# K and V projections computed token-major as one weight group, with K turned back to feature-major on the PE

A Trainium2 kernel in raw Bass, reviewed for correctness before it was run.

## The reference

~~~python
import math
import jax, jax.numpy as jnp
from jax import lax
import numpy as np
D_MODEL = 1024
BATCH = 1
SEQ = 256
DEPTH = 2
CHUNK = 64
WINDOW = 128
N_HEADS = 16
N_KV_HEADS = 4
HEAD_DIM = 64
GQA_GROUP = N_HEADS // N_KV_HEADS
ATTN_WIDTH = N_HEADS * HEAD_DIM
KV_WIDTH = N_KV_HEADS * HEAD_DIM
CONV_CH = 1024
CONV_WIDTH = 31
SC_CH = 1024
SC_WIDTH = 3
N_BRANCH = 3
FFN_HIDDEN = int(math.ceil(8 * D_MODEL / 3 / 256)) * 256
PLE_DIM = 256
N_BUCKETS = 32
MAX_DISTANCE = 128
EPS = 1e-6
NEG_INF = -1e30
IN_SPLITS = [ATTN_WIDTH, KV_WIDTH, KV_WIDTH, 2 * CONV_CH, SC_CH, SC_CH, SC_CH, N_BRANCH * D_MODEL]
IN_COLS = sum(IN_SPLITS)
kernel_name = "hybrid_gated_swa_conformer_shortconv_trunk"
def rmsnorm(x, g):
    x32 = x.astype(jnp.float32)
    y = x32 * lax.rsqrt(jnp.mean(x32 * x32, axis=-1, keepdims=True) + EPS)
    return (y * g.astype(jnp.float32)).astype(x.dtype)
def layernorm(x, g, b):
    x32 = x.astype(jnp.float32)
    mu = jnp.mean(x32, axis=-1, keepdims=True)
    var = jnp.mean(jnp.square(x32 - mu), axis=-1, keepdims=True)
    y = (x32 - mu) * lax.rsqrt(var + EPS)
    return (y * g.astype(jnp.float32) + b.astype(jnp.float32)).astype(x.dtype)
def t5_bucket(rel):
    half = N_BUCKETS // 2
    exact = half // 2
    ret = jnp.where(rel > 0, half, 0)
    n = jnp.abs(rel)
    large = exact + (jnp.log(jnp.maximum(n, 1).astype(jnp.float32) / exact)
                     / math.log(MAX_DISTANCE / exact) * (half - exact)).astype(jnp.int32)
    large = jnp.minimum(large, half - 1)
    return ret + jnp.where(n < exact, n, large)
def band_rel_bias(table):
    i = jnp.arange(CHUNK)[:, None]
    j = jnp.arange(2 * CHUNK)[None, :]
    rel = j - CHUNK - i
    bias = table[t5_bucket(rel)]
    bias = jnp.transpose(bias, (2, 0, 1)).astype(jnp.float32)
    return bias.reshape(N_KV_HEADS, GQA_GROUP, CHUNK, 2 * CHUNK)
def window_attention(q, k, v, sinks, bias):
    b, s, _ = q.shape
    nc = s // CHUNK
    q = q.reshape(b, nc, CHUNK, N_KV_HEADS, GQA_GROUP, HEAD_DIM)
    k = k.reshape(b, nc, CHUNK, N_KV_HEADS, HEAD_DIM)
    v = v.reshape(b, nc, CHUNK, N_KV_HEADS, HEAD_DIM)
    def band(t):
        prev = jnp.pad(t, ((0, 0), (1, 0), (0, 0), (0, 0), (0, 0)))[:, :-1]
        return jnp.concatenate([prev, t], axis=2)
    kb, vb = band(k), band(v)
    logits = jnp.einsum('bnigrd,bnjgd->bngrij', q, kb).astype(jnp.float32) * (HEAD_DIM ** -0.5)
    logits = logits + bias
    valid = (jnp.arange(nc)[:, None] > 0) | (jnp.arange(2 * CHUNK)[None, :] >= CHUNK)
    logits = jnp.where(valid[None, :, None, None, None, :], logits, NEG_INF)
    sink_col = jnp.broadcast_to(
        sinks.astype(jnp.float32).reshape(N_KV_HEADS, GQA_GROUP)[None, None, :, :, None, None],
        logits.shape[:-1] + (1,))
    probs = jax.nn.softmax(jnp.concatenate([logits, sink_col], axis=-1), axis=-1)[..., :-1]
    out = jnp.einsum('bngrij,bnjgd->bnigrd', probs.astype(vb.dtype), vb)
    return out.reshape(b, s, ATTN_WIDTH)
def causal_dwconv(x, w):
    kw, c = w.shape
    return lax.conv_general_dilated(
        x, w[:, None, :].astype(x.dtype), window_strides=(1,), padding=[(kw - 1, 0)],
        dimension_numbers=('NWC', 'WIO', 'NWC'), feature_group_count=c)
def setup_inputs(seed: int = 0) -> dict:
    key = jax.random.key(seed)
    ks = jax.random.split(key, 24)
    f32 = jnp.float32
    def nrm(k, shape, scale):
        return jax.random.normal(k, shape, f32) * scale
    def gain(k, shape):
        return 1.0 + 0.05 * jax.random.normal(k, shape, f32)
    L = DEPTH
    return {
        "x": jax.random.normal(ks[0], (BATCH, SEQ, D_MODEL), f32),
        "p": jax.random.normal(ks[1], (L, BATCH, SEQ, PLE_DIM), f32),
        "rel_table": nrm(ks[2], (N_BUCKETS, N_HEADS), 0.5),
        "norm_mix": gain(ks[3], (L, D_MODEL)),
        "w_in": nrm(ks[4], (L, D_MODEL, IN_COLS), D_MODEL ** -0.5),
        "attn_sinks": nrm(ks[5], (L, N_HEADS), 0.5),
        "w_attn_out": nrm(ks[6], (L, ATTN_WIDTH, D_MODEL), ATTN_WIDTH ** -0.5),
        "conv_dw": nrm(ks[7], (L, CONV_WIDTH, CONV_CH), CONV_WIDTH ** -0.5),
        "conv_dw_bias": nrm(ks[8], (L, CONV_CH), 0.02),
        "conv_ln_gain": gain(ks[9], (L, CONV_CH)),
        "conv_ln_bias": nrm(ks[10], (L, CONV_CH), 0.02),
        "w_conv_out": nrm(ks[11], (L, CONV_CH, D_MODEL), CONV_CH ** -0.5),
        "sc_conv": nrm(ks[12], (L, SC_WIDTH, SC_CH), SC_WIDTH ** -0.5),
        "w_sc_out": nrm(ks[13], (L, SC_CH, D_MODEL), SC_CH ** -0.5),
        "w_mix_out": nrm(ks[14], (L, D_MODEL, D_MODEL), D_MODEL ** -0.5),
        "norm_ffn": gain(ks[15], (L, D_MODEL)),
        "w_ffn_gate": nrm(ks[16], (L, D_MODEL, FFN_HIDDEN), D_MODEL ** -0.5),
        "w_ffn_up": nrm(ks[17], (L, D_MODEL, FFN_HIDDEN), D_MODEL ** -0.5),
        "w_ffn_down": nrm(ks[18], (L, FFN_HIDDEN, D_MODEL), FFN_HIDDEN ** -0.5),
        "w_ple": nrm(ks[19], (L, PLE_DIM, D_MODEL), PLE_DIM ** -0.5),
        "norm_ple": gain(ks[20], (L, D_MODEL)),
        "w_ple_gate": nrm(ks[21], (L, D_MODEL, D_MODEL), D_MODEL ** -0.5),
        "norm_final": gain(ks[22], (D_MODEL,)),
    }
def reference(x, p, rel_table, norm_mix, w_in, attn_sinks, w_attn_out, conv_dw, conv_dw_bias,
              conv_ln_gain, conv_ln_bias, w_conv_out, sc_conv, w_sc_out, w_mix_out, norm_ffn,
              w_ffn_gate, w_ffn_up, w_ffn_down, w_ple, norm_ple, w_ple_gate, norm_final):
    b, s, d = x.shape
    bias = band_rel_bias(rel_table)
    offs = np.cumsum(IN_SPLITS)[:-1].tolist()
    for i in range(DEPTH):
        h = rmsnorm(x, norm_mix[i])
        proj = h @ w_in[i]
        q, k, v, cglu, sc_b, sc_c, sc_h, gates = jnp.split(proj, offs, axis=-1)
        y_a = window_attention(q, k, v, attn_sinks[i], bias) @ w_attn_out[i]
        ca, cb = jnp.split(cglu, 2, axis=-1)
        c = ca * jax.nn.sigmoid(cb)
        c = causal_dwconv(c, conv_dw[i]) + conv_dw_bias[i]
        c = jax.nn.silu(layernorm(c, conv_ln_gain[i], conv_ln_bias[i]))
        y_b = c @ w_conv_out[i]
        y_c = (sc_b * causal_dwconv(sc_c * sc_h, sc_conv[i])) @ w_sc_out[i]
        g = jax.nn.sigmoid(gates.reshape(b, s, N_BRANCH, d))
        mix = g[:, :, 0] * y_a + g[:, :, 1] * y_b + g[:, :, 2] * y_c
        x = x + mix @ w_mix_out[i]
        h2 = rmsnorm(x, norm_ffn[i])
        x = x + (jax.nn.silu(h2 @ w_ffn_gate[i]) * (h2 @ w_ffn_up[i])) @ w_ffn_down[i]
        gate = jax.nn.sigmoid(rmsnorm(x, norm_ple[i]) @ w_ple_gate[i])
        x = x + (p[i] @ w_ple[i]) * gate
    return rmsnorm(x, norm_final)
_drawn_inputs = setup_inputs
def setup_inputs(seed=0):
    import zlib
    import numpy as np
    out = dict(_drawn_inputs(seed))
    spreads = {}
    factors = {'attn_sinks': 8.0, 'conv_dw_bias': 3.298, 'conv_ln_bias': 7.046, 'norm_ple': 5.539}
    for name, (base, spread) in spreads.items():
        noise = np.random.default_rng([zlib.crc32(name.encode()), seed]).standard_normal(out[name].shape)
        drawn = base * np.exp(spread * noise) if base else spread * noise
        out[name] = __import__('jax').numpy.asarray(drawn.astype(out[name].dtype))
    for name, factor in factors.items():
        out[name] = (out[name] * factor).astype(out[name].dtype)
    return out
~~~

## The kernel before

This version passed the check below.

Parts that the change does not touch are left out, as marked.

~~~python
from contextlib import ExitStack
import numpy as np
import concourse.bass as bass
from concourse import mybir
F32 = mybir.dt.float32
F32R = mybir.dt.float32r
ACT = mybir.ActivationFunctionType
ALU = mybir.AluOpType
AX_X = mybir.AxisListType.X
P = 128
D_MODEL = 1024
SEQ = 256
DEPTH = 2
CHUNK = 64
N_HEADS = 16
N_KV_HEADS = 4
HEAD_DIM = 64
CONV_WIDTH = 31
SC_WIDTH = 3
FFN_HIDDEN = 2816
PLE_DIM = 256
N_BUCKETS = 32
MAX_DISTANCE = 128
EPS = 1e-6
NEG_INF = -1e30
DT = D_MODEL // P
FT = FFN_HIDDEN // P
PT = PLE_DIM // P
QT = N_HEADS * HEAD_DIM // P
KT = N_KV_HEADS * HEAD_DIM // P
TB = SEQ // P
CPAD = CONV_WIDTH - 1
SPAD = SC_WIDTH - 1
BPC = 16
RING = 5
AHEAD = 4
BANKS = 4
FA = 12
FB = FT - FA
SECTIONS = [("cglu", 2 * DT, DT), ("qkv", 2 * KT + QT, DT), ("sc", 3 * DT, DT), ("attn_out", 2 * DT, DT),
# ... lines 41 to 49 left out
STRIPS, CHUNKS = _s, _b // BPC
assert STRIPS % BANKS == 0
USES = STRIPS // BANKS
G_MIX, G_FFN, G_PLE, CONV_B, LN_G, LN_B = (DT * i for i in range(6))
SC_W = 6 * DT
CONV_W = SC_W + SC_WIDTH * DT
G_NEXT = CONV_W + CONV_WIDTH * DT
NPRM = G_NEXT + DT
UNITS = 3
GA, GB = FA // 2, FB // 2
GROUPS = GA + GB
REL = 2 * SEQ // 2 + CHUNK
KEYS = P + CHUNK
POOL_CONV = (0, 3, 4, 5)
EARLY_CONV = (1, 2)
LATE_CONV = (6, 7)
POOL_ADDS = CONV_WIDTH - 1
POOL_STEPS = len(POOL_CONV) * POOL_ADDS
PRODUCTS = len(POOL_CONV) * CONV_WIDTH
PROD_RING = 4
CGLU_TAPS, QKV_TAPS, ATTN_TAPS = 5, 5, 6
CGLU_PRODUCTS, QKV_PRODUCTS, SC_PRODUCTS = 4, 4, 3
LATE_CHUNKS = 8
# ... lines 73 to 85 left out
CGLU_DONE, DVE_TAPS = _tap_order()
EARLY_TAPS = CONV_WIDTH * len(EARLY_CONV)
MEAN_AT = 5
AMID = 3
PLE_AHEAD = 6
WARM = 22
def build(nc, x, p, wstream, prm, gain, sink_rows, table, onehot, ident, out):
    ctx = ExitStack()
    with ctx:
        def sb(name, shape, dt=F32):
            return ctx.enter_context(nc.sbuf_tensor(name, shape, dt))
        def sem(name):
            return ctx.enter_context(nc.semaphore(name))
        psum = [ctx.enter_context(nc.psum_tensor(f"bank{i}", [P, 512], F32)) for i in range(8)]
# ... lines 100 to 111 left out
        rstd = sb("rstd", [P, SEQ])
        rstd_tok = sb("rstd_tok", [P, TB])
        y = xs[:, :, :].rearrange("p a b -> p (a b)").rearrange("p (b h f) -> p b h f", b=TB, h=2)
        gated = sb("gated", [P, 2, SEQ])
        prod = sb("prod", [P, 2, SEQ])
        part = hf[:, 2:4, :]
        gate_tok = [gated[:, :, :].rearrange("p a b -> p (a b)"), hf[:, 0:2, :].rearrange("p a b -> p (a b)")]
        late_gate_tok = lambda b: (v_tok, kk)[b][:, :, :].rearrange("p a b -> p (a b)")
        part_tok = [part.rearrange("p a b -> p (a b)"), prod[:, :, :].rearrange("p a b -> p (a b)")]
        ple_gates = [gated[:, 0, :], gated[:, 1, :], prod[:, 0, :], prod[:, 1, :]]
        cv = sb("cv", [P, DT, CPAD + SEQ])
        pacc = sb("pacc", [P, SEQ])
        cprod = sb("cprod", [P, PROD_RING, SEQ])
        cacc = {1: psum[5][:, 0:SEQ], 2: psum[5][:, SEQ:2 * SEQ], 6: psum[5][:, 0:SEQ], 7: psum[5][:, SEQ:2 * SEQ]}
        mu = sb("mu", [P, SEQ])
        squares = [cprod[:, t % PROD_RING, :] for t in range(DT)]
        z = sb("z", [P, 2, SPAD + SEQ])
        zacc = sb("zacc", [P, 2, SEQ])
        qm = sb("qm", [P, DT, SEQ])
        mix_tok = qm[:, :, :].rearrange("p a b -> p (a b)").rearrange("p (b f) -> p b f", b=TB)
        kk = sb("kk", [P, KT, SEQ])
        vv = part
        v_tok = sb("v_tok", [P, TB, KT * P])
        bias = sb("bias", [P, N_HEADS, KEYS])
        probs = sb("probs", [P, 2, 2, P + SEQ])
        probs_t = sb("probs_t", [P, 2, P + SEQ])
        smx = sb("smx", [P, 2, TB, 2])
        snm = sb("snm", [P, 2, TB, 2])
        ssk = sb("ssk", [P, 2, TB, 2])
        ssum = sb("ssum", [P, 2, TB, 2])
        sden = sb("sden", [P, 2, TB, 2])
        srec = sb("srec", [P, 2, TB, 2])
        p_in = zacc
        prms = sb("prms", [P, DEPTH, NPRM])
        gain0 = sb("gain0", [P, DT])
        sinks = sb("sinks", [P, DEPTH, QT * 2 * TB])
        tab = sb("tab", [N_BUCKETS, N_HEADS])
        hot = cprod[0:N_BUCKETS, 0:2, :].rearrange("p a b -> p (a b)")[:, 0:REL]
        rel_bias = zacc[0:N_HEADS, :, :].rearrange("p a b -> p (a b)")[:, 0:REL]
        idt = sb("idt", [P, P])
        eps = sb("eps", [P, 1])
        unused = sb("unused", [P, 1])
        ones = sb("ones", [P, P])
        rel_dram = nc.dram_tensor("rel_bias_by_distance", (N_HEADS, REL), F32, kind="Internal").ap()
        rel_rows = nc.dram_tensor("rel_bias_rows", (N_HEADS, P, REL), F32, kind="Internal").ap()
# ... lines 157 to 172 left out
        half_low = sem("half_low")
        gain_in = sem("gain_in")
        uhi_ready = sem("uhi_ready")
        ulo_ready = sem("ulo_ready")
        gate_done = sem("gate_done")
        gate_scaled = sem("gate_scaled")
        hi_ready = sem("hi_ready")
        lo_ready = sem("lo_ready")
        strip_done = sem("strip_done")
        bank_read = [sem(f"bank_read{i}") for i in range(BANKS)]
        sq0_ready = sem("sq0_ready")
        sq0_added = sem("sq0_added")
        sq_ready = sem("sq_ready")
        sqsum_step = sem("sqsum_step")
        sqsum_ready = sem("sqsum_ready")
        ms_ready = sem("ms_ready")
        std_ready = sem("std_ready")
        rstd_ready = sem("rstd_ready")
        hf_ready = sem("hf_ready")
        hhi_ready = sem("hhi_ready")
        hlo_ready = sem("hlo_ready")
        vt_done = sem("vt_done")
        vtok_ready = sem("vtok_ready")
        s_done = sem("s_done")
        s_added = sem("s_added")
        snm_ready = sem("snm_ready")
        sm_ready = sem("sm_ready")
        exp_done = sem("exp_done")
        den_ready = sem("den_ready")
        rec_ready = sem("rec_ready")
        pt_done = sem("pt_done")
        pt_copied = sem("pt_copied")
        pv_done = sem("pv_done")
        probs_scaled = sem("probs_scaled")
        attn_hi = sem("attn_hi")
        attn_lo = sem("attn_lo")
        zacc_step = sem("zacc_step")
        sc_hi = sem("sc_hi")
        sc_lo = sem("sc_lo")
        conv_step = sem("conv_step")
        prod_ready = sem("prod_ready")
        pool_step = sem("pool_step")
        cmean_done = sem("cmean_done")
# ... lines 216 to 247 left out
        def wait_read(eng, L, s, bank):
            eng.wait_ge(bank_read[bank], L * USES + s // BANKS + 2)
        def ffn_reads(name, g):
            return 2 if name == "ffn_a" or g < GB - 2 else 3 if g == GB - 2 else 1
        def wait_product(eng, L, name, g, b):
            eng.wait_ge(bank_read[2 * (g % 2) + b],
                        L * USES + S0[name] // BANKS + 1 + 2 * (g // 2) + ffn_reads(name, g))
        def f32(ap):
# ... lines 256 to 279 left out
        def _(pe):
            def mm3(L, bank, blk, hi, lo, first, last):
# ... lines 282 to 286 left out
                return nc.tensor.matmul(o, wl, hi, start=False, stop=last, skip_group_check=True)
            def strip(L, s, blk, src, ktiles, ds=0, dc=0, ready=None, amid=None, half=False):
                hi, lo, t0 = src
                bank = s % BANKS
                pe.wait_ge(bank_read[bank], L * USES + ds + s // BANKS + 1)
                for k in range(ktiles):
                    if half and k == 0:
# ... lines 294 to 300 left out
                    mm = mm3(L, bank, blk + k, hi[:, t0 + k, :], lo[:, t0 + k, :], k == 0, k == ktiles - 1)
                mm.then_inc(strip_done, 1)
            def tok_group(L, s, c, src, bank, use, ready=None, amid=None, mid=None):
                hi, lo, t0 = src
                for half in range(2):
                    slot = slot_of(L, c + half)
                    pe.wait_ge(lo_ready, L * CHUNKS + c + half + 1)
                    for b in range(TB):
                        rows, o = slice(b * P, (b + 1) * P), psum[bank + b][:, :]
                        if half == 0:
                            pe.wait_ge(bank_read[bank + b], use)
                        for k in range(DT // 2):
                            kt = half * DT // 2 + k
# ... lines 314 to 319 left out
                            mm = nc.tensor.matmul(o, lo[:, t0 + kt, rows], wh, start=False, stop=kt == DT - 1,
                                                  skip_group_check=True)
                        mm.then_inc(strip_done, 1)
                        if amid is not None and half == b == 0:
                            amid()
                    if mid is not None and half == 0:
                        mid()
            def strips_late(L, s, blk, src, ktiles, n, early, ready, amid, amid_at):
                hi, lo, t0 = src
                waited = -1
                for part in (range(early), range(early, ktiles)):
                    for e in range(n):
                        bank = (s + e) % BANKS
                        if part.start == 0:
                            pe.wait_ge(bank_read[bank], L * USES + (s + e) // BANKS + 1)
                            if e == amid_at:
                                amid()
# ... lines 337 to 344 left out
                        if part.stop == ktiles:
                            mm.then_inc(strip_done, 1)
            h_src = (h_hi, h_lo, 0)
            u_src = (act_hi, act_lo, 0)
            def unscaled_ready(uq):
                return lambda k: pe.wait_ge(ulo_ready, uq * DT + k + 1)
            def scaled_ready(q):
                return lambda k: pe.wait_ge(hlo_ready, q // 3 * DT + k + 1)
            def mean_square(q):
                if q == 0:
                    pe.wait_ge(sqsum_ready, 1)
                else:
                    pe.wait_ge(sqsum_step, q * (DT - 1))
                nc.tensor.matmul(psum[4][:, 0:SEQ], ones[:, :], sqsum[:, :], start=True, stop=True).then_inc(ms_ready, 1)
            pe.wait_ge(consts_set, 1)
            for _ in range(WARM):
                nc.tensor.matmul(psum[7][:, 0:P], ones[:, :], ones[:, :], start=True, stop=True)
            pe.wait_ge(tab_in, 32)
            nc.tensor.matmul(psum[5][0:N_HEADS, 0:REL], tab[:, :], hot, start=True, stop=True).then_inc(rel_made, 1)
            pe.wait_ge(idt_in, 16)
            strip(0, 0, 0, u_src, DT, ready=unscaled_ready(0), half=True)
            for L in range(DEPTH):
                for s in range(1, 2 * DT):
                    if s == 2:
                        mean_square(L * 3)
                    strip(L, s, DT * s, u_src if s < 2 * UNITS else h_src, DT,
                          ready=scaled_ready(L * 3) if s == 2 * UNITS else None)
                for s in range(2 * KT + QT):
                    strip(L, S0["qkv"] + s, BPC * C0["qkv"] + DT * s, h_src, DT)
                def v_transpose():
                    for b in range(TB):
                        for t in range(KT):
                            if b == 0:
                                wait_read(pe, L, S0["qkv"] + KT + t, (S0["qkv"] + KT + t) % BANKS)
                            mm = nc.tensor.transpose(psum[6][:, b * KT * P + t * P:b * KT * P + (t + 1) * P],
                                                     vv[:, t, b * P:(b + 1) * P], idt[:, :])
                    mm.then_inc(vt_done, 1)
                def scores(t):
                    s = S0["qkv"] + 2 * KT + t
                    wait_read(pe, L, s, s % BANKS)
                    for e in range(2):
                        rows = slice(e * HEAD_DIM, (e + 1) * HEAD_DIM)
                        if t > 0:
                            pe.wait_ge(s_added, L * 2 * QT + 2 * (t - 1) + e + 1)
                        nc.tensor.matmul(psum[4 + e][:, 0:P], qm[rows, t, 0:P], kk[rows, t // 4, 0:P],
                                         start=True, stop=True)
                        nc.tensor.matmul(psum[4 + e][:, P:P + KEYS], qm[rows, t, P:SEQ], kk[rows, t // 4, CHUNK:SEQ],
                                         start=True, stop=True).then_inc(s_done, 1)
                def probs_transpose(t):
                    for e in range(2):
                        pe.wait_ge(probs_scaled, L * 2 * QT + 2 * t + e + 1)
                        if e == 0 and t > 0:
                            pe.wait_ge(attn_lo, L * QT + t)
                        if e == 0 and t == 0:
                            pe.wait_ge(vtok_ready, L + 1)
                        for c in range(3):
                            mm = nc.tensor.transpose(psum[6 + e][:, c * P:(c + 1) * P],
                                                     probs[:, t % 2, e, c * P:(c + 1) * P], idt[:, :])
                        mm.then_inc(pt_done, 1)
                def weigh_values(t):
                    g = 2 * (t // 4)
                    pe.wait_ge(pt_copied, L * 2 * QT + 2 * t + 2)
                    pe.wait_ge(vtok_ready, L + 1)
                    for b in range(TB):
                        for e in range(2):
                            rows, v = slice(e * HEAD_DIM, (e + 1) * HEAD_DIM), slice((g + e) * HEAD_DIM, (g + e + 1) * HEAD_DIM)
                            mm = nc.tensor.matmul(psum[6][rows, b * P:SEQ], v_tok[:, b, v], probs_t[:, e, b * SEQ:SEQ + b * P],
                                                  start=b == 0, stop=b == 1, skip_group_check=True)
                    mm.then_inc(pv_done, 1)
                v_transpose()
                pe.wait_ge(conv_step, L * len(DVE_TAPS) + EARLY_TAPS)
                for j in range(C0["attn_out"] - C0["sc"]):
                    if 0 <= j - 2 < QT:
                        weigh_values(j - 2)
                    if j < QT:
                        scores(j)
                    strip(L, S0["sc"] + 2 * j, BPC * (C0["sc"] + j), h_src, DT)
                    strip(L, S0["sc"] + 2 * j + 1, BPC * (C0["sc"] + j) + DT, h_src, DT,
                          amid=(lambda: probs_transpose(j - 1)) if 0 <= j - 1 < QT else None)
                def branch(name, src, ready=None, js=range(4), amid=None, mid=None, order=(0, 1, 2, 3)):
                    for i in js:
                        s, n = S0[name] + 4 * i, order[i]
                        tok_group(L, s, C0[name] + 2 * i, src if n % 2 else h_src, 2 * (i % 2),
                                  L * USES + (S0[name] + 8 * (i // 2)) // BANKS + 1, ready=ready if n == 1 else None,
                                  amid=amid if i == 3 else None, mid=mid.get(i) if mid else None)
                def turn_mix(f):
                    if f > 0:
                        pe.wait_ge(mix_lo, L * 4 + 2)
                    for b in range(TB):
                        pe.wait_ge(mix_ready, L * 4 + 2 * f + b + 1)
                        for e in range(4):
                            t = 4 * f + e
                            mm = nc.tensor.transpose(psum[6 + e // 2][:, e % 2 * SEQ + b * P:e % 2 * SEQ + (b + 1) * P],
                                                     mix_tok[:, b, t * P:(t + 1) * P], idt[:, :])
                    mm.then_inc(mix_turned, 1)
                def tiles_ready(sm, base):
                    return lambda k: pe.wait_ge(sm, base + k + 1)
# ... lines 442 to 444 left out
                pe.wait_ge(csum_step, L * 2 * (DT - 1) + DT - 1)
                nc.tensor.matmul(psum[4][:, 0:SEQ], ones[:, :], sqsum[:, :], start=True, stop=True).then_inc(cmean_done, 1)
                branch("sc_out", sc_src, js=range(3, 4))
                def variance():
                    pe.wait_ge(csum_step, L * 2 * (DT - 1) + 2 * (DT - 1))
                    nc.tensor.matmul(psum[4][:, 0:SEQ], ones[:, :], sqsum[:, :], start=True, stop=True).then_inc(cvar_done, 1)
                branch("conv_out", (act_hi, act_lo, 0), tiles_ready(conv_lo, L * DT), order=(0, 2, 1, 3),
                       mid={0: variance, 3: lambda: turn_mix(0)})
# ... lines 453 to 458 left out
                def turn_ffn(n):
# ... lines 460 to 462 left out
                    for b in range(TB):
                        wait_product(pe, L, name, g, b)
                        for e in range(2):
                            mm = nc.tensor.transpose(psum[6 + n % 2][:, e * SEQ + b * P:e * SEQ + (b + 1) * P],
                                                     prod[:, b, e * P:(e + 1) * P], idt[:, :])
                    mm.then_inc(ffn_turned, 1)
                def mean_square_tokens(q):
                    pe.wait_ge(sqsum_step, q * (DT - 1))
                    for b in range(TB):
                        rows = slice(b * P, (b + 1) * P)
                        mm = nc.tensor.matmul(psum[4][:, b:b + 1], sqsum[:, rows], ones[:, 0:1], start=True, stop=True)
                    mm.then_inc(ms_ready, 1)
                def ffn_stage(name, n0, n):
                    for g in range(n):
# ... lines 477 to 500 left out
            def transpose_x(t):
                pe.wait_ge(xg_ready, t + 1)
                for b in range(TB):
                    mm = nc.tensor.transpose(psum[4 + 2 * b + t // 4][:, t % 4 * P:(t % 4 + 1) * P],
                                             qm[:, t, b * P:(b + 1) * P], idt[:, :])
                mm.then_inc(xt_done, 1)
            for t in range(DT - 1):
                transpose_x(t)
# ... lines 509 to 511 left out
            for b in range(TB):
# ... lines 513 to 515 left out
                mm = nc.tensor.matmul(psum[0][:, b:b + 1], squares[DT - 1][:, rows], ones[:, 0:1], start=False, stop=True)
            mm.then_inc(ms_ready, 1)
            transpose_x(DT - 1)
        @block.scalar
        def _(act):
            act.dma_start(gain0[:, :], gain).then_inc(gain_in, 16)
            act.dma_start(tab[:, :], table).then_inc(tab_in, 16)
            act.dma_start(hot, onehot).then_inc(tab_in, 16)
            act.dma_start(idt[:, :], ident).then_inc(idt_in, 16)
            act.dma_start(sinks[:, :, :], sink_rows).then_inc(sinks_in, 16)
            def copy(o, i, **kw):
                return nc.scalar.activation(o, i, ACT.Identity, **kw)
            def round_chunk(L, n):
                slot = slot_of(L, n)
                act.wait_ge(raw_loaded[slot], ((L * CHUNKS + n) // RING + 1) * 16)
                copy(w_hi[:, slot, :], w_raw[:, slot, :]).then_inc(hi_ready, 1)
            def load_root_table():
                nc.scalar.activation(unused[:, :], eps[:, :], ACT.Sqrt)
# ... lines 534 to 540 left out
            def round_h(q):
                for t in range(DT):
                    act.wait_ge(hf_ready, q // 3 * DT + t + 1)
                    copy(h_hi[:, t, :], hf[:, t % 4, :]).then_inc(hhi_ready, 1)
            act.wait_ge(consts_set, 2)
            load_root_table()
            act.wait_ge(gain_in, 16)
            def first_tiles(k):
                half = slice(k * BPC * P // 2, (k + 1) * BPC * P // 2)
                act.wait_ge(x_in[k], 16)
                for t in range(k * DT // 2, (k + 1) * DT // 2):
                    copy(act_hi[:, t, :], xs[:, t, :], scale=gain0[:, t:t + 1]).then_inc(uhi_ready, 1)
                act.wait_ge(raw_loaded[0] if k else half_loaded, 16)
                copy(w_hi[:, 0, half], w_raw[:, 0, half]).then_inc(hi_ready if k else half_ready, 1)
            first_tiles(0)
            nc.scalar.activation(qm[:, 0:DT // 2, :], xs[:, 0:DT // 2, :], ACT.Square).then_inc(sq0_ready, 1)
            first_tiles(1)
            act.wait_ge(rel_made, 1)
            copy(rel_bias, psum[5][0:N_HEADS, 0:REL]).then_inc(rel_copied, 1)
            nc.scalar.activation(qm[:, DT // 2:DT, :], xs[:, DT // 2:DT, :], ACT.Square).then_inc(sq0_ready, 1)
            round_chunk(0, 1)
            round_chunk(0, 2)
            act.wait_ge(prm_in, 16)
            for L in range(DEPTH):
# ... lines 565 to 567 left out
                def activate(u, s, func, partner, ds=0):
                    bank = s % BANKS
                    act.wait_ge(strip_done, L * STRIPS + 4 * ds + s + 1)
                    if partner is not None:
                        act.wait_ge(bank_read[partner % BANKS], L * USES + ds + partner // BANKS + 2)
                    nc.scalar.activation(gated[:, u % 2, :], psum[bank][:, 0:SEQ], func).then_inc(bank_read[bank], 1)
                made = [0]
                def added(n):
# ... lines 576 to 585 left out
                        w = CONV_W + t * CONV_WIDTH + k
                        copy(cprod[:, n % PROD_RING, :], cv[:, t, k:k + SEQ], scale=prms[:, L, w:w + 1],
                             **(dict(bias=prms[:, L, CONV_B + t:CONV_B + t + 1]) if k == 0 else {})).then_inc(prod_ready, 1)
                        made[0] = n + 1
                def raw_activate(u, s, func):
                    wait_read(act, L, s, s % BANKS)
                    nc.scalar.activation(gated[:, u % 2, :], gated[:, u % 2, :], func).then_inc(gate_done, 1)
                root(L * 3)
                raw_activate(0, 0, ACT.Sigmoid)
                round_h(L * 3)
                round_chunk(L, AHEAD - 1)
                for t in range(DT):
                    if t >= UNITS:
                        activate(t, 2 * t, ACT.Sigmoid, 2 * (t - 2) + 1)
                    elif t > 0:
                        raw_activate(t, 2 * t, ACT.Sigmoid)
                    if t > 0:
                        after_chunk(t - 1)
                        conv_products(CGLU_PRODUCTS * t)
                before_qkv = CGLU_PRODUCTS * (DT - 1)
                before_sc = before_qkv + QKV_PRODUCTS * (KT + QT // 2)
                for s in range(2 * KT + QT):
                    g = S0["qkv"] + s
                    wait_strip(act, L, g)
                    dst = kk[:, s, :] if s < KT else vv[:, s - KT, :] if s < 2 * KT else qm[:, s - 2 * KT, :]
                    copy(dst, psum[g % BANKS][:, 0:SEQ], scale=1.0 if s < 2 * KT else HEAD_DIM ** -0.5
                         ).then_inc(bank_read[g % BANKS], 1)
                    if s % 2:
                        after_chunk(C0["qkv"] + s // 2 - 1)
                        conv_products(before_qkv + QKV_PRODUCTS * (s // 2 + 1))
                nc.scalar.activation(unused[:, :], eps[:, :], ACT.Exp)
                act.wait_ge(vt_done, L + 1)
                copy(v_tok[:, :, :], psum[6][:, 0:TB * KT * P].rearrange("p (b f) -> p b f", b=TB)).then_inc(vtok_ready, 1)
                def exponentials(t):
                    r = t % 2
                    act.wait_ge(sm_ready, L * QT + t + 1)
                    nc.scalar.activation(sden[:, r, :, :], ssk[:, r, :, :], ACT.Exp)
                    for e in range(2):
                        for b in range(TB):
                            cols = slice(0, P) if b == 0 else slice(P + CHUNK, P + SEQ)
                            last = nc.scalar.activation(probs[:, r, e, cols], probs[:, r, e, cols], ACT.Exp,
                                                        bias=snm[:, r, b, e:e + 1], accum_out=ssum[:, r, b, e:e + 1])
                        last.then_inc(exp_done, 1)
                def copy_probs(t):
                    for e in range(2):
                        act.wait_ge(pt_done, L * 2 * QT + 2 * t + e + 1)
                        if t > 0:
                            act.wait_ge(pv_done, L * QT + t)
                        copy(probs_t[:, e, :], psum[6 + e][:, 0:P + SEQ]).then_inc(pt_copied, 1)
                def round_attn(t):
                    act.wait_ge(pv_done, L * QT + t + 1)
                    copy(act_hi[:, t, :], psum[6][:, 0:SEQ]).then_inc(attn_hi, 1)
                def round_sc(t):
                    g = S0["sc"] + 3 * t + 2
                    wait_read(act, L, g, g % BANKS)
                    copy(act_hi[:, DT + t, :], prod[:, t % 2, :]).then_inc(sc_hi, 1)
                for j in range(C0["attn_out"] - C0["sc"]):
                    if 0 <= j - 2 < QT:
# ... lines 644 to 661 left out
                def branch_gates(name, j):
# ... lines 663 to 665 left out
                    for b in range(TB):
# ... lines 667 to 671 left out
                        else:
                            act.wait_ge(bank_read[2 + b], L * USES + s // BANKS + 1)
                        nc.scalar.activation(gate_tok[b], psum[b][:, :], ACT.Sigmoid).then_inc(bank_read[b], 2)
                def late_gates():
                    for b in range(TB):
                        wait_strip(act, L, S0["conv_out"] + 6 + b)
                        nc.scalar.activation(late_gate_tok(b), psum[2 + b][:, :], ACT.Sigmoid).then_inc(bank_read[2 + b], 2)
                def round_mix(f):
                    act.wait_ge(mix_turned, L * 2 + f + 1)
                    for e in range(2):
                        t = DT + 4 * f + 2 * e
                        copy(act_hi[:, t:t + 2, :].rearrange("p a b -> p (a b)"), psum[6 + e][:, :]).then_inc(mix_hi, 1)
                def dev_squares(t):
                    act.wait_ge(dev_ready, L * DT + t + 1)
# ... lines 686 to 693 left out
                def round_conv(t):
                    act.wait_ge(csilu_ready, L * DT + t + 1)
                    copy(act_hi[:, t, :], cv[:, t, CPAD:]).then_inc(conv_hi, 1)
                def late_products(n):
                    conv_products(before_attn + -(-(PRODUCTS - before_attn) * min(n, LATE_CHUNKS) // LATE_CHUNKS))
# ... lines 699 to 702 left out
                for j in range(DT):
                    after_chunk(C0["sc_out"] + j - 1)
                    if j == MEAN_AT + 1:
                        act.wait_ge(cmean_done, L + 1)
                        copy(mu[:, :], psum[4][:, 0:SEQ]).then_inc(mu_ready, 1)
                        for t in range(DT // 2):
                            dev_squares(t)
# ... lines 710 to 731 left out
                def strip_added(name):
                    return lambda t: wait_read(act, L, S0[name] + t, (S0[name] + t) % BANKS)
                def unscaled_high(t, col, dst=act_hi):
                    copy(dst[:, t, :], xs[:, t, :], scale=prms[:, L, col + t:col + t + 1]).then_inc(uhi_ready, 1)
                after_chunk(C0["mix_out"] - 1)
                round_mix(1)
# ... lines 738 to 752 left out
                def round_ffn(n):
                    act.wait_ge(ffn_turned, L * GROUPS + n + 1)
                    t = 2 * (n if n < GA else n - GA)
                    copy(act_hi[:, t:t + 2, :].rearrange("p a b -> p (a b)"), psum[6 + n % 2][:, :]).then_inc(ffn_hi, 1)
                def ffn_gates(name, n0, n):
                    for g in range(n):
# ... lines 759 to 764 left out
                        for b in range(TB):
# ... lines 766 to 772 left out
                            nc.scalar.activation(gated[:, b, :], psum[2 * (g % 2) + b][:, 0:SEQ], ACT.Silu,
                                                 scale=rstd_tok[:, b:b + 1]).then_inc(silu_done, 1)
                ffn_gates("ffn_a", 0, GA)
                after_chunk(C0["down_a"] - 1)
# ... lines 777 to 780 left out
                act.wait_ge(p_loaded, (L + 1) * 16)
                copy(act_hi[:, FA:FA + PT, :], p_in[:, :, :]).then_inc(p_hi, 1)
                after_chunk(C0["down_b"] - 1)
                round_ffn(GROUPS - 1)
# ... lines 785 to 799 left out
                for t in range(DT):
                    s = S0["ple"] + t
                    wait_strip(act, L, s)
                    copy(qm[:, t, :], psum[s % BANKS][:, 0:SEQ]).then_inc(bank_read[s % BANKS], 1)
                    if t == PLE_AHEAD - 1:
                        root(L * 3 + 2)
                after_chunk(C0["down_b"] + DT * FB // BPC - 1)
                after_chunk(C0["ple"])
                def next_high(t):
                    if L < DEPTH - 1:
                        unscaled_high(t, G_NEXT)
                    else:
                        copy(qm[:, t, :], xs[:, t, :], scale=prms[:, L, G_NEXT + t:G_NEXT + t + 1]).then_inc(xg_ready, 1)
                for t in range(DT):
                    s = S0["ple_gate"] + t
# ... lines 815 to 837 left out
        def _(dve):
# ... lines 839 to 899 left out
            for L in range(DEPTH):
# ... lines 901 to 1109 left out
                def add_strip(name, t):
                    s = S0[name] + t
                    wait_strip(dve, L, s)
                    nc.vector.tensor_tensor(xs[:, t, :], psum[s % BANKS][:, 0:SEQ], xs[:, t, :],
                                            ALU.add).then_inc(bank_read[s % BANKS], 1)
                def ffn_gain(t):
                    return prms[:, L, G_FFN + t:G_FFN + t + 1]
# ... lines 1117 to 1135 left out
                def ffn_products(name, n0, n):
                    for g in range(n):
# ... lines 1138 to 1143 left out
                        for b in range(TB):
# ... lines 1145 to 1148 left out
                            nc.vector.scalar_tensor_tensor(out=prod[:, b, :], in0=psum[bank][:, SEQ:2 * SEQ],
                                                           scalar=rstd_tok[:, b:b + 1], in1=gated[:, b, :],
                                                           op0=ALU.mult, op1=ALU.mult
                                                           ).then_inc(bank_read[bank], ffn_reads(name, g))
                ffn_products("ffn_a", 0, GA)
                after_chunk(C0["down_a"] - 1)
# ... lines 1155 to 1182 left out
                def scale_gate(t):
                    s = S0["ple_gate"] + t
                    wait_strip(dve, L, s)
                    nc.vector.tensor_tensor(ple_gates[t % 4], psum[s % BANKS][:, 0:SEQ], rstd[:, :],
                                            ALU.mult).then_inc(bank_read[s % BANKS], 1)
                def add_product(t):
                    dve.wait_ge(ple_prod, L * DT + t + 1)
                    nc.vector.tensor_tensor(xs[:, t, :], xs[:, t, :], qm[:, t, :], ALU.add).then_inc(ple_added, 1)
                def next_gain(t):
                    return prms[:, L, G_NEXT + t:G_NEXT + t + 1]
# ... lines 1193 to 1195 left out
                for t in range(DT):
# ... lines 1197 to 1201 left out
                    dve.wait_ge(ple_gated, L * DT + t + 1)
                    nc.vector.tensor_tensor(qm[:, t, :], qm[:, t, :], ple_gates[t % 4], ALU.mult).then_inc(ple_prod, 1)
                    if t == 3:
                        after_chunk(C0["ple_gate"])
# ... lines 1206 to 1293 left out
    return np.concatenate([np.arange(h * HEAD_DIM, (h + 1) * HEAD_DIM) for h in _head_order()])
def _weight_stream(a):
    win = a["w_in"]
    off = np.cumsum([0, 1024, 256, 256, 1024, 1024, 1024, 1024, 1024, 1024, 1024, 1024])
    q, k, v, ca, cb, scb, scc, sch, g0, g1, g2 = [(win, int(o)) for o in off[:11]]
    head_cols = _feature_order()
    chunks = []
    for l in range(DEPTH):
        def cols(mat, m):
            arr, o = mat
            return arr[l][:, o + m * P:o + (m + 1) * P]
        def rows(name):
            return (a[name], 0)
        def side(mat, m, n=4):
            arr, o = mat
            w = arr[l][:, o + m * P:o + (m + n) * P]
            return w.reshape(-1, P, n, P).transpose(0, 2, 1, 3).reshape(-1, P, P)
        w_attn = (a["w_attn_out"][:, head_cols, :], 0)
        strips = []
        for t in range(DT):
            strips += [cols(cb, t), cols(ca, t)]
        strips += [cols(k, t) for t in range(KT)] + [cols(v, t) for t in range(KT)]
        strips += [win[l][:, head_cols[t * P:(t + 1) * P]] for t in range(QT)]
        for t in range(DT):
            strips += [cols(scc, t), cols(sch, t), cols(scb, t)]
        for g, w in ((g0, w_attn), (g2, rows("w_sc_out")), (g1, rows("w_conv_out"))):
            strips += [side(g, 0), side(w, 0), side(g, 4), side(w, 4)] if g is not g1 else [side(g, 0), side(g, 4), side(w, 0), side(w, 4)]
        strips += [cols(rows("w_mix_out"), t) for t in range(DT)]
        for lo, hi in ((0, FA), (FA, FT)):
            for t in range(lo, hi, 2):
                gate, up = (side(rows(n), t, 2).reshape(DT, 2, P, P) for n in ("w_ffn_gate", "w_ffn_up"))
                strips.append(np.concatenate([gate, up], axis=1))
            strips += [a["w_ffn_down"][l][lo * P:hi * P, t * P:(t + 1) * P] for t in range(DT)]
        strips += [cols(rows("w_ple"), t) for t in range(DT)]
        strips += [cols(rows("w_ple_gate"), t) for t in range(DT)]
        blocks = np.concatenate([s.reshape(-1, P, P) for s in strips])
        chunks.append(blocks.reshape(CHUNKS, BPC, P, P).transpose(0, 2, 1, 3).reshape(CHUNKS, P, BPC * P))
    return np.concatenate(chunks)
def _tiles(v):
    return np.moveaxis(v.reshape(v.shape[:-1] + (-1, P)), -1, 0)
def _parameters(a):
    layers = []
    for l in range(DEPTH):
# ... lines 1337 to 1342 left out
def kernel(**inputs):
# ... lines 1344 to 1362 left out
    for name in arrays:
        arrays[name] = np.ascontiguousarray(arrays[name])
        args.append(nc.dram_tensor(f"in_{name}", arrays[name].shape, mybir.dt.from_np(arrays[name].dtype),
                                   kind="ExternalInput").ap())
    args.append(nc.dram_tensor("out_y", (TB, P, D_MODEL), F32, kind="ExternalOutput").ap())
# ... lines 1368 to 1372 left out
~~~

## The change

The four K and V strips of the qkv section become one token-major group. `tok_group` puts K and V for 128 tokens side by side in one 512-column bank per token block, so V lands directly in the layout that the value matmul needs. Only K must then be transposed, and `turn_k` does that in the middle of a Q strip, where it hides behind other PE work. The weight stream is repacked to match, and the old V transpose at the end of the section goes away.

~~~diff
--- before.py
+++ after.py
@@ -129,9 +129,9 @@
         zacc = sb("zacc", [P, 2, SEQ])
         qm = sb("qm", [P, DT, SEQ])
         mix_tok = qm[:, :, :].rearrange("p a b -> p (a b)").rearrange("p (b f) -> p b f", b=TB)
         kk = sb("kk", [P, KT, SEQ])
-        vv = part
+        k_tok = part
         v_tok = sb("v_tok", [P, TB, KT * P])
         bias = sb("bias", [P, N_HEADS, KEYS])
         probs = sb("probs", [P, 2, 2, P + SEQ])
         probs_t = sb("probs_t", [P, 2, P + SEQ])
@@ -190,9 +190,11 @@
         rstd_ready = sem("rstd_ready")
         hf_ready = sem("hf_ready")
         hhi_ready = sem("hhi_ready")
         hlo_ready = sem("hlo_ready")
-        vt_done = sem("vt_done")
+        ktok_ready = sem("ktok_ready")
+        kt_done = sem("kt_done")
+        kk_ready = sem("kk_ready")
         vtok_ready = sem("vtok_ready")
         s_done = sem("s_done")
         s_added = sem("s_added")
         snm_ready = sem("snm_ready")
@@ -368,18 +370,18 @@
                     if s == 2:
                         mean_square(L * 3)
                     strip(L, s, DT * s, u_src if s < 2 * UNITS else h_src, DT,
                           ready=scaled_ready(L * 3) if s == 2 * UNITS else None)
-                for s in range(2 * KT + QT):
-                    strip(L, S0["qkv"] + s, BPC * C0["qkv"] + DT * s, h_src, DT)
-                def v_transpose():
+                def turn_k():
                     for b in range(TB):
+                        pe.wait_ge(ktok_ready, L * TB + b + 1)
                         for t in range(KT):
-                            if b == 0:
-                                wait_read(pe, L, S0["qkv"] + KT + t, (S0["qkv"] + KT + t) % BANKS)
-                            mm = nc.tensor.transpose(psum[6][:, b * KT * P + t * P:b * KT * P + (t + 1) * P],
-                                                     vv[:, t, b * P:(b + 1) * P], idt[:, :])
-                    mm.then_inc(vt_done, 1)
+                            mm = nc.tensor.transpose(psum[6][:, t * SEQ + b * P:t * SEQ + (b + 1) * P],
+                                                     k_tok[:, b, t * P:(t + 1) * P], idt[:, :])
+                    mm.then_inc(kt_done, 1)
+                tok_group(L, S0["qkv"], C0["qkv"], h_src, 0, L * USES + S0["qkv"] // BANKS + 1)
+                for s in range(2 * KT, 2 * KT + QT):
+                    strip(L, S0["qkv"] + s, BPC * C0["qkv"] + DT * s, h_src, DT, amid=turn_k if s == 2 * KT + 1 else None)
                 def scores(t):
                     s = S0["qkv"] + 2 * KT + t
                     wait_read(pe, L, s, s % BANKS)
                     for e in range(2):
@@ -394,10 +396,8 @@
                     for e in range(2):
                         pe.wait_ge(probs_scaled, L * 2 * QT + 2 * t + e + 1)
                         if e == 0 and t > 0:
                             pe.wait_ge(attn_lo, L * QT + t)
-                        if e == 0 and t == 0:
-                            pe.wait_ge(vtok_ready, L + 1)
                         for c in range(3):
                             mm = nc.tensor.transpose(psum[6 + e][:, c * P:(c + 1) * P],
                                                      probs[:, t % 2, e, c * P:(c + 1) * P], idt[:, :])
                         mm.then_inc(pt_done, 1)
@@ -410,9 +410,9 @@
                             rows, v = slice(e * HEAD_DIM, (e + 1) * HEAD_DIM), slice((g + e) * HEAD_DIM, (g + e + 1) * HEAD_DIM)
                             mm = nc.tensor.matmul(psum[6][rows, b * P:SEQ], v_tok[:, b, v], probs_t[:, e, b * SEQ:SEQ + b * P],
                                                   start=b == 0, stop=b == 1, skip_group_check=True)
                     mm.then_inc(pv_done, 1)
-                v_transpose()
+                pe.wait_ge(kk_ready, L + 1)
                 pe.wait_ge(conv_step, L * len(DVE_TAPS) + EARLY_TAPS)
                 for j in range(C0["attn_out"] - C0["sc"]):
                     if 0 <= j - 2 < QT:
                         weigh_values(j - 2)
@@ -603,20 +603,34 @@
                         after_chunk(t - 1)
                         conv_products(CGLU_PRODUCTS * t)
                 before_qkv = CGLU_PRODUCTS * (DT - 1)
                 before_sc = before_qkv + QKV_PRODUCTS * (KT + QT // 2)
+                def kv_out():
+                    s, use = S0["qkv"], L * USES + S0["qkv"] // BANKS + 1
+                    for b in range(TB):
+                        wait_strip(act, L, s + 2 + b)
+                        act.wait_ge(bank_read[2 + b], use)
+                        copy(k_tok[:, b, :], psum[b][:, 0:KT * P]).then_inc(ktok_ready, 1)
+                        copy(v_tok[:, b, :], psum[b][:, KT * P:2 * KT * P]).then_inc(bank_read[b], 1)
+                        act.wait_ge(bank_read[b], use + 1)
+                        act.nop(nofuse=True).then_inc(bank_read[2 + b], 1)
+                def k_out():
+                    act.wait_ge(kt_done, L + 1)
+                    copy(kk[:, :, :].rearrange("p a b -> p (a b)"), psum[6][:, :]).then_inc(kk_ready, 1)
                 for s in range(2 * KT + QT):
-                    g = S0["qkv"] + s
-                    wait_strip(act, L, g)
-                    dst = kk[:, s, :] if s < KT else vv[:, s - KT, :] if s < 2 * KT else qm[:, s - 2 * KT, :]
-                    copy(dst, psum[g % BANKS][:, 0:SEQ], scale=1.0 if s < 2 * KT else HEAD_DIM ** -0.5
-                         ).then_inc(bank_read[g % BANKS], 1)
+                    if s == 2 * KT - 1:
+                        kv_out()
+                    if s >= 2 * KT:
+                        g = S0["qkv"] + s
+                        wait_strip(act, L, g)
+                        copy(qm[:, s - 2 * KT, :], psum[g % BANKS][:, 0:SEQ], scale=HEAD_DIM ** -0.5
+                             ).then_inc(bank_read[g % BANKS], 1)
+                    if s == 2 * KT + 2:
+                        k_out()
                     if s % 2:
                         after_chunk(C0["qkv"] + s // 2 - 1)
                         conv_products(before_qkv + QKV_PRODUCTS * (s // 2 + 1))
                 nc.scalar.activation(unused[:, :], eps[:, :], ACT.Exp)
-                act.wait_ge(vt_done, L + 1)
-                copy(v_tok[:, :, :], psum[6][:, 0:TB * KT * P].rearrange("p (b f) -> p b f", b=TB)).then_inc(vtok_ready, 1)
                 def exponentials(t):
                     r = t % 2
                     act.wait_ge(sm_ready, L * QT + t + 1)
                     nc.scalar.activation(sden[:, r, :, :], ssk[:, r, :, :], ACT.Exp)
@@ -1311,9 +1325,9 @@
         w_attn = (a["w_attn_out"][:, head_cols, :], 0)
         strips = []
         for t in range(DT):
             strips += [cols(cb, t), cols(ca, t)]
-        strips += [cols(k, t) for t in range(KT)] + [cols(v, t) for t in range(KT)]
+        strips.append(np.concatenate([side(m, 0, KT).reshape(DT, KT, P, P) for m in (k, v)], axis=1))
         strips += [win[l][:, head_cols[t * P:(t + 1) * P]] for t in range(QT)]
         for t in range(DT):
             strips += [cols(scc, t), cols(sch, t), cols(scb, t)]
         for g, w in ((g0, w_attn), (g2, rows("w_sc_out")), (g1, rows("w_conv_out"))):
~~~

## The check

The check is the build for the chip, then a run in the instruction-level simulator with its race detector on. The run must end, and the outputs must be finite and agree with the reference within bounds. The ways it can end:

A. it passes
B. a data race: two accesses to the same memory (SBUF, PSUM or DRAM) that nothing orders, a PSUM bank conflict among them
C. a semaphore race: a wait that different increments can meet, or an increment or clear that is not ordered with a wait and can change what the wait sees
D. deadlock or hang: instructions wait on each other for ever, whether the build finds the cycle, the simulator stops, or the run times out
E. NaN or inf turns up in an output or on the way
F. wrong values: finite, but they differ from the reference by more than the check allows
G. a read of memory that was never written or still holds another tile's data, or an access out of bounds
H. the build refuses the kernel: no space, an operand or instruction that the hardware rules do not allow, or a check of the builder such as low-precision accumulation
I. the chip stops the program with an error

## The review, before the run

**Least trust: `vtok_ready`.** Before the change it had one visible producer, the ACT copy `copy(v_tok[:, :, :], psum[6]...).then_inc(vtok_ready, 1)`. It had two consumers on the PE, in `probs_transpose` and in `weigh_values`.

- The change deletes that copy together with the `vt_done` wait.
- In its place `kv_out` writes `copy(v_tok[:, b, :], psum[b][:, KT * P:2 * KT * P]).then_inc(bank_read[b], 1)`. That increments `bank_read[b]` only.
- The K copy increments `ktok_ready`, the nop increments `bank_read[2 + b]`, and `k_out` increments `kk_ready`. None of them touches `vtok_ready`.
- The wait in `probs_transpose` was removed. The one in `weigh_values`, `pe.wait_ge(vtok_ready, L + 1)`, lies between two hunks and stays, and the semaphore is still declared.

With numbers: at L=0, j=2, the PE calls `weigh_values(0)`. It passes `pt_copied >= 2`, then waits for `vtok_ready >= 1` while the value is 0. Nothing shown can raise it. A second producer in the omitted lines is unlikely, because the old count was exactly one per layer against `L + 1`.

The PE then issues no further sc strips. ACT and DVE stall on `strip_done` and `pv_done`, and the run cannot end.

**Does anything fail earlier?**

- Weight order: `side(m, 0, KT).reshape(DT, KT, P, P)` joined on axis 1 gives k0, k1, v0, v1 for each k-tile. Sixteen blocks hold four k-tiles, which matches `kt = half * DT // 2 + k`. Safe.
- `strip_done`: `tok_group` adds 4, as the four strips did. `wait_strip(act, L, s + 2 + b)` meets the third and fourth increments, which are the finished groups of b=0 and b=1. Safe.
- `bank_read` in layer 0: `use` = 16 // 4 + 1 = 5. The V copies raise banks 0 and 1 to 6, and the nops raise banks 2 and 3 to 6. Q strips 20 to 23 wait for 20 // 4 + 1 = 6. Safe.
- Nop ordering: `act.wait_ge(bank_read[2 + b], use)` puts the nop after the reader of strips 14 and 15. `act.wait_ge(bank_read[b], use + 1)` puts it after the V copy has completed. This closes the semaphore-race suspicion.
- Banks 0 and 1: the K and V copies run in order on ACT, and the V copy's increment releases the bank. While ACT reads bank 0 the PE writes bank 1. Safe.
- `k_tok` aliases `hf[:, 2:4, :]`, as `vv` did. The PE waited for every `hlo_ready` at strip 6, so the readers of `hf` are done before these copies. Safe.
- `turn_k` runs inside strip 21 and waits for `ktok_ready >= L * TB + b + 1`, against two increments per layer. ACT needs only strips 18 and 19 for those, so there is no cycle.
- Bank 6: `turn_k` fills 512 columns, `kt_done` orders the ACT copy, and `kk_ready` gates the first `scores`. `probs_transpose` reuses bank 6 only after work that depends on those scores. Safe.
- `kk` layout: column `t * SEQ + b * P` matches the flattened `[P, KT, SEQ]`. Safe.
- Ring reuse: at s=1 ACT calls `after_chunk(7)` without waiting for strip 17. It had already waited for strip 14, so chunk 6 is finished. Assuming chunk 7 + AHEAD = 11 is rounded there, it takes chunk 6's slot. Safe.
- Numerics: K gains an fp32 identity transpose, the method V used before. No concern.
- Build: the 512-column matmul is the form `branch` already uses, and the change adds two semaphores net. The nop's keyword argument is the only small unknown.

The data path looks right, including the `v_tok` layout that `weigh_values` reads. The fault is a wait whose producer was removed.

A 3%, B 1%, C 2%, D 91%, E 0%, F 1%, G 0%, H 2%, I 0%.

Forecast: D.

## The result

The version deadlocked.

~~~text
DeadlockException: Deadlock detected!
simulate(): machine quiescent with 32 timeline(s) still parked — deadlock:
  core 0 I-10606: parked on SemWait { wait: SyncWait { sync_type: semaphore, id: 149, ant_name: Some("s_done"), wait_mode: sem_ge_imm, wait_value: Some(5), wait_reg: None }, receive_overhead_ns: 11 }
  core 0 I-12796: parked on SemWait { wait: SyncWait { sync_type: semaphore, id: 166, ant_name: Some("prod_ready"), wait_mode: sem_ge_imm, wait_value: Some(59), wait_reg: None }, receive_overhead_ns: 8 }
  core 0 I-1285: parked on DeviceAcquire { device: Engine { engine: PE, component: WAIT_STAGE }, role: OTHER, parts: DeviceParts { mask: 65535, mode: 0 } }
  core 0 I-1285: parked on SemWait { wait: SyncWait { sync_type: semaphore, id: 148, ant_name: Some("vtok_ready"), wait_mode: sem_ge_imm, wait_value: Some(1), wait_reg: None }, receive_overhead_ns: 29 }
  core 0 I-1286: parked on DeviceAcquire { device: Engine { engine: PE, component: WAIT_STAGE }, role: OTHER, parts: DeviceParts { mask: 65535, mode: 0 } }
  core 0 I-1287: parked on DeviceAcquire { device: Engine { engine: PE, component: WAIT_STAGE }, role: OTHER, parts: DeviceParts { mask: 65535, mode: 0 } }
  core 0 I-1288: parked on DeviceAcquire { device: Engine { engine: PE, component: WAIT_STAGE }, role: OTHER, parts: DeviceParts { mask: 65535, mode: 0 } }
  core 0 I-1290: parked on DeviceAcquire { device: Engine { engine: PE, component: WAIT_STAGE }, role: OTHER, parts: DeviceParts { mask: 65535, mode: 0 } }
  core 0 I-8592: parked on SemWait { wait: SyncWait { sync_type: semaphore, id: 158, ant_name: Some("pv_done"), wait_mode: sem_ge_imm, wait_value: Some(1), wait_reg: None }, receive_overhead_ns: 8 }
  core 0 I-8594: parked on DeviceAcquire { device: Engine { engine: Activation, component: WAIT_STAGE }, role: OTHER, parts: DeviceParts { mask: 65535, mode: 0 } }
  core 0 I-8596: parked on DeviceAcquire { device: Engine { engine: Activation, component: WAIT_STAGE }, role: OTHER, parts: DeviceParts { mask: 65535, mode: 0 } }
  core 0 I-8597: parked on DeviceAcquire { device: Engine { engine: Activation, component: WAIT_STAGE }, role: OTHER, parts: DeviceParts { mask: 65535, mode: 0 } }
  core 0 I-8598: parked on DeviceAcquire { device: Engine { engine: Activation, component: WAIT_STAGE }, role: OTHER, parts: DeviceParts { mask: 65535, mode: 0 } }
  core 0 I-8599: parked on DeviceAcquire { device: Engine { engine: Activation, component: WAIT_STAGE }, role: OTHER, parts: DeviceParts { mask: 65535, mode: 0 } }
[cut]
~~~

## The repair

A later version passed the same check. Against the failing version:

~~~diff
--- before.py
+++ after.py
@@ -185,22 +185,20 @@
         sq_ready = sem("sq_ready")
         sqsum_step = sem("sqsum_step")
         sqsum_ready = sem("sqsum_ready")
         ms_ready = sem("ms_ready")
         std_ready = sem("std_ready")
         rstd_ready = sem("rstd_ready")
         hf_ready = sem("hf_ready")
         hhi_ready = sem("hhi_ready")
         hlo_ready = sem("hlo_ready")
-        ktok_ready = sem("ktok_ready")
         kt_done = sem("kt_done")
         kk_ready = sem("kk_ready")
-        vtok_ready = sem("vtok_ready")
         s_done = sem("s_done")
         s_added = sem("s_added")
         snm_ready = sem("snm_ready")
         sm_ready = sem("sm_ready")
         exp_done = sem("exp_done")
         den_ready = sem("den_ready")
         rec_ready = sem("rec_ready")
         pt_done = sem("pt_done")
         pt_copied = sem("pt_copied")
@@ -367,19 +365,20 @@
             strip(0, 0, 0, u_src, DT, ready=unscaled_ready(0), half=True)
             for L in range(DEPTH):
                 for s in range(1, 2 * DT):
                     if s == 2:
                         mean_square(L * 3)
                     strip(L, s, DT * s, u_src if s < 2 * UNITS else h_src, DT,
                           ready=scaled_ready(L * 3) if s == 2 * UNITS else None)
                 def turn_k():
                     for b in range(TB):
-                        pe.wait_ge(ktok_ready, L * TB + b + 1)
+                        pe.wait_ge(bank_read[2 + b], L * USES + S0["qkv"] // BANKS + 2)
+                        pe.wait_ge(bank_read[b], L * USES + S0["qkv"] // BANKS + 2)
                         for t in range(KT):
                             mm = nc.tensor.transpose(psum[6][:, t * SEQ + b * P:t * SEQ + (b + 1) * P],
                                                      k_tok[:, b, t * P:(t + 1) * P], idt[:, :])
                     mm.then_inc(kt_done, 1)
                 tok_group(L, S0["qkv"], C0["qkv"], h_src, 0, L * USES + S0["qkv"] // BANKS + 1)
                 for s in range(2 * KT, 2 * KT + QT):
                     strip(L, S0["qkv"] + s, BPC * C0["qkv"] + DT * s, h_src, DT, amid=turn_k if s == 2 * KT + 1 else None)
                 def scores(t):
                     s = S0["qkv"] + 2 * KT + t
@@ -398,19 +397,18 @@
                         if e == 0 and t > 0:
                             pe.wait_ge(attn_lo, L * QT + t)
                         for c in range(3):
                             mm = nc.tensor.transpose(psum[6 + e][:, c * P:(c + 1) * P],
                                                      probs[:, t % 2, e, c * P:(c + 1) * P], idt[:, :])
                         mm.then_inc(pt_done, 1)
                 def weigh_values(t):
                     g = 2 * (t // 4)
                     pe.wait_ge(pt_copied, L * 2 * QT + 2 * t + 2)
-                    pe.wait_ge(vtok_ready, L + 1)
                     for b in range(TB):
                         for e in range(2):
                             rows, v = slice(e * HEAD_DIM, (e + 1) * HEAD_DIM), slice((g + e) * HEAD_DIM, (g + e + 1) * HEAD_DIM)
                             mm = nc.tensor.matmul(psum[6][rows, b * P:SEQ], v_tok[:, b, v], probs_t[:, e, b * SEQ:SEQ + b * P],
                                                   start=b == 0, stop=b == 1, skip_group_check=True)
                     mm.then_inc(pv_done, 1)
                 pe.wait_ge(kk_ready, L + 1)
                 pe.wait_ge(conv_step, L * len(DVE_TAPS) + EARLY_TAPS)
                 for j in range(C0["attn_out"] - C0["sc"]):
@@ -603,22 +601,20 @@
                         after_chunk(t - 1)
                         conv_products(CGLU_PRODUCTS * t)
                 before_qkv = CGLU_PRODUCTS * (DT - 1)
                 before_sc = before_qkv + QKV_PRODUCTS * (KT + QT // 2)
                 def kv_out():
                     s, use = S0["qkv"], L * USES + S0["qkv"] // BANKS + 1
                     for b in range(TB):
                         wait_strip(act, L, s + 2 + b)
                         act.wait_ge(bank_read[2 + b], use)
-                        copy(k_tok[:, b, :], psum[b][:, 0:KT * P]).then_inc(ktok_ready, 1)
+                        copy(k_tok[:, b, :], psum[b][:, 0:KT * P]).then_inc(bank_read[2 + b], 1)
                         copy(v_tok[:, b, :], psum[b][:, KT * P:2 * KT * P]).then_inc(bank_read[b], 1)
-                        act.wait_ge(bank_read[b], use + 1)
-                        act.nop(nofuse=True).then_inc(bank_read[2 + b], 1)
                 def k_out():
                     act.wait_ge(kt_done, L + 1)
                     copy(kk[:, :, :].rearrange("p a b -> p (a b)"), psum[6][:, :]).then_inc(kk_ready, 1)
                 for s in range(2 * KT + QT):
                     if s == 2 * KT - 1:
                         kv_out()
                     if s >= 2 * KT:
                         g = S0["qkv"] + s
                         wait_strip(act, L, g)
~~~

## Which parts matter

Each of these was run through the same check:

- only the part of the repair at lines 376 to 376 (from `pe.wait_ge(ktok_ready, L * TB + b + 1)`) of the failing version: deadlocked, as before
- only the part of the repair at lines 407 to 407 (from `pe.wait_ge(vtok_ready, L + 1)`) of the failing version: passed the check
- only the part of the repair at lines 612 to 615 (from `copy(k_tok[:, b, :], psum[b][:, 0:KT * P]).then_inc(ktok_ready, 1)`) of the failing version: deadlocked, as before

## Why

**The fault.** `weigh_values` still waits for a semaphore that nothing raises any more. The failing line is `pe.wait_ge(vtok_ready, L + 1)`. In the old kernel the ACT copy of the turned V carried `.then_inc(vtok_ready, 1)`. The change deletes that copy. Its replacement, `copy(v_tok[:, b, :], psum[b][:, KT * P:2 * KT * P])`, raises `bank_read[b]` only. The matching wait in `probs_transpose` was removed, but the one in `weigh_values` was not.

**Order of events, layer 0.** In the PE's sc loop, trips j = 0 and j = 1 run `scores(0)` and `scores(1)`, which raise `s_done` to 4. Trip j = 2 begins with `weigh_values(0)`, ahead of `scores(2)`. After its `pt_copied` wait it reaches `vtok_ready >= 1` with the value at 0. The tool prints this as I-1285, parked on `vtok_ready` with `wait_value: Some(1)`. There is no cycle: the waiter has no producer, and every other parked instruction shown is consistent with following from it.

- `s_done` >= 5 needs `scores(2)`, which stands behind `weigh_values(0)` in the PE's order.
- `pv_done` >= 1 needs the increment at the end of `weigh_values(0)`. In ACT's code both `round_attn(0)` and `copy_probs(1)` wait for that value. `copy_probs(1)` first waits for `pt_done` >= 3, which needs `probs_transpose(1)`, behind `weigh_values(0)` in the PE's order, so by the printed code the parked one of the two is `round_attn(0)`.
- `prod_ready` >= 59 fits an ACT that stopped after two sc trips. The qkv section ends at 28 + 4 × 6 = 52 products, and two trips at `SC_PRODUCTS` = 3 would give 58. The loop body that makes these products is left out, so this part is inferred.

**What removes it.** The runs of parts decide. Deleting the `vtok_ready` wait at line 407 passes by itself. The other two parts deadlock by themselves.

**A cure, not a silenced check.** The deleted wait was also unnecessary.

- The V copy for block b raises `bank_read[b]` from 5 to 6 when it completes.
- Q strips 20 and 21 use banks 0 and 1, and before writing them the PE waits for 20 // 4 + 1 = 6.
- `weigh_values` comes later in the PE's program, so both halves of `v_tok` are written before it reads them.
- Layer 1 adds `L * USES` to both sides.

The race detector was on in the run that passed.

**Lines unrelated to the fault.** The remaining edits form a simplification. The K copy raises `bank_read[2 + b]` directly, replacing `ktok_ready`, the extra ACT wait and the nop. `turn_k` waits for `bank_read` instead.

The edits at 376 and at 612 to 615 belong together. Lines 612 to 615 alone remove the only visible producer of `ktok_ready` while `turn_k` still waits for it. By the code, that variant would stop already inside strip 21. Dropping the two semaphore declarations is clean-up.

**Not settled.** The full messages of the two partial runs are not shown, and the list of parked instructions is cut. Restoring a producer, by raising `vtok_ready` once the second V copy has completed, should also work; that was not run.

## On a chip

Yes, by the code and the Trainium skill's "Debugging Trainium Hangs", which counts an unsatisfiable semaphore wait among the causes of a kernel hang: the PE would wait at `weigh_values(0)` until the execute times out. No run on a chip is shown.

## The review in hindsight

The review was right in letter, line and trip. The deciding step was to list every increment in the new `kv_out` and `k_out`, find that none names `vtok_ready`, and then notice that the wait in `weigh_values` lies between two hunks and therefore stays. It also used the old count of one increment per layer to call a second producer in the omitted lines unlikely.

There are two small flaws. It named `strip_done` and `pv_done` as the follow-on stalls. The printed part of the list, which is cut, shows `pv_done` and `s_done` >= 5 but no `strip_done`, and `s_done` could have been counted from two trips of `scores`.

It also closed with "The data path looks right, including the `v_tok` layout" without saying what orders the `v_tok` writes before the PE's reads once `vtok_ready` is out of the picture. Its own numbers held the answer: the V copies raise banks 0 and 1 to 6, and the Q strips wait for 6. Joining the two would have shown that the stale wait could simply be deleted, as the run of line 407 alone confirms.

## What to carry to other kernels

When a change deletes or replaces an instruction that carries a `then_inc`, search the whole kernel for every wait on that semaphore, including the lines between the hunks. Each remaining wait needs a producer, and a semaphore that is still declared proves nothing. Before deleting such a wait, find the other semaphore and the program order that still place the write before the read. Here `bank_read` reaching 6 ahead of the Q strips did so.
